# Gated delta-rule and window-pooling branches, merged, projected and normalised

A Trainium2 kernel in raw Bass, and a series of changes to it. Each change is traced through the code, then its result is given.

The kernel normalises 528 token rows, projects them with matmuls whose operands are split into high and low parts, and runs a pooling branch of four groups and a chunked delta-rule branch of eight head pairs. While PE computes the projection windows of one pair, the step function `delta(d, m)` interleaves an earlier pair d on PE, ACT and DVE, and gpsimd runs a loop with one trip per pair. Each pair reuses the same SBUF buffers (`kq`, `cur`, `ts`, `sz`) and the PSUM tensors `pt` and `pg`. gpsimd stores each finished `sz` to the DRAM scratch `y_d`, which later stages load, gate, merge, project and normalise. All order between engines comes from explicit semaphores, whose wait counts grow by a fixed number per pair.

## The inputs

The reference program's inputs, by name, type and shape:

~~~text
x: float32 [1, 512, 2048]
meta_tokens: float32 [16, 2048]
norm_w: float32 [1, 2048]
w_in: float32 [1, 2048, 14368]
conv_w: float32 [1, 4, 6144]
A_log: float32 [1, 16]
dt_bias: float32 [1, 16]
pool_mix: float32 [1, 4, 256, 256]
pool_scale: float32 [1, 1024]
dn_norm_w: float32 [1, 128]
w_pool_out: float32 [1, 1024, 2048]
w_dn_out: float32 [1, 2048, 2048]
w_o: float32 [1, 2048, 2048]
final_norm_w: float32 [2048]
~~~

## The kernel

This version passes the check below. Parts that the changes do not touch are left out, as marked.

~~~python
from contextlib import ExitStack
import concourse.bass as bass
from concourse import mybir
F32 = mybir.dt.float32
F32R = mybir.dt.float32r
ALU = mybir.AluOpType
ACT = mybir.ActivationFunctionType
AX_X = mybir.AxisListType.X
P = 128
D = 2048
SEQ = 512
META = 16
T = SEQ + META
HALF = T // 2
KT = D // P
PW = 1024
GROUPS = 4
GD = PW // GROUPS
WINDOWS = (2, 4, 8, 16)
HEADS = 16
PAIRS = HEADS // 2
HD = 128
DNW = HEADS * HD
TAPS = 4
C = 64
PAD = C - META
NCH = (T + PAD) // C
LEVELS = 6
GC = 3
NG = NCH // GC
EPS = 1e-6
NEG = -3.0e4
COL_U, COL_ZP = 0, PW
COL_Q, COL_K, COL_V, COL_Z = 2 * PW, 2 * PW + DNW, 2 * PW + 2 * DNW, 2 * PW + 3 * DNW
COL_BA = 2 * PW + 4 * DNW
COL_GATE = COL_BA + 2 * HEADS
CW = 256
UK = 8
CP_PAIR0 = 2 * GROUPS
CP_GATE0 = CP_PAIR0 + 4 * PAIRS
NGATE = 2 * D // CW
NCP = CP_GATE0 + NGATE
CI, CI2, CMUP = 0, 128, 192
CLEV = 256
CEPS = CLEV + C * LEVELS
NCONST = CEPS + 1
CU, CONES, CHA, CHB = (NCONST + P * i for i in range(4))
NTILE_CONV = 3 * HEADS
ROW_NORM, ROW_PS, ROW_DN = 2 * NTILE_CONV, 2 * NTILE_CONV + KT, 2 * NTILE_CONV + KT + PW // P
NROW_A, NROW_B = ROW_DN + 1, 2 * NTILE_CONV
BETA, GCUM, NBEG, EG, EDEC, GLA, GLB = range(7)
NKIND = 7
def constants():
# ... lines 54 to 70 left out
    return c
def need(engine, semaphore, value):
    if isinstance(value, int) and value < 1:
        return
    engine.wait_ge(semaphore, value)
def build(nc, x, meta_tokens, norm_w, w_in, conv_w, A_log, dt_bias, pool_mix, pool_scale, dn_norm_w,
          w_pool_out, w_dn_out, w_o, final_norm_w, consts, out):
    gates_d = nc.dram_tensor("gates_scratch", (2 * D, SEQ), F32, kind="Internal").ap()
    y_d = nc.dram_tensor("branch_scratch", (PW + DNW, SEQ), F32, kind="Internal").ap()
    outer = ExitStack()
    with outer:
        def tensors(stack):
            def sb(name, shape, dt=F32):
                return stack.enter_context(nc.sbuf_tensor(name, shape, dt))
            return sb
        def sem(name):
            return outer.enter_context(nc.semaphore(name))
# ... lines 88 to 97 left out
        WORK = 24 * SEQ + 3 * UK * CW
        class Layout:
            def __init__(self):
                self.stack, self.at = ExitStack(), 0
            def tensor(self, name, shape, dt=F32):
                n = 1
                for k in shape:
                    n *= k
                self.at += n
                return self.stack.enter_context(nc.sbuf_tensor(name, [P] + list(shape), dt))
            def skip_to(self, column):
                assert column >= self.at, (column, self.at)
                if column > self.at:
                    self.tensor(f"skip{self.stack_id}_{self.at}", [column - self.at])
            def close(self):
                self.stack.close()
        def layout(number):
            made = Layout()
            made.stack_id = number
            return made
# ... lines 118 to 209 left out
        pj = [outer.enter_context(nc.psum_tensor(f"pj{i}", [P, 2, 512], F32)) for i in range(2)]
        pg = [outer.enter_context(nc.psum_tensor(f"pg{i}", [P, 512], F32)) for i in range(NG)]
        pt = outer.enter_context(nc.psum_tensor("pt", [P, 512], F32))
# ... lines 213 to 223 left out
        ba_tr, ba_tok = sem("ba_tr"), sem("ba_tok")
        tab_act, tab_dve, tab_mid, tab_mm = sem("tab_act"), sem("tab_dve"), sem("tab_mid"), sem("tab_mm")
        zeroed = sem("zeroed")
        hi_done, lo_done, pe_piece, proj_evac = sem("hi_done"), sem("lo_done"), sem("pe_piece"), sem("proj_evac")
        pool_add, pool_step, mix_mm, yp_done, yp_stored = sem("pool_add"), sem("pool_step"), sem("mix_mm"), sem("yp_done"), sem("yp_stored")
        conv_cur, conv_step = sem("conv_cur"), sem("conv_step")
        gate_stored = [sem("gate_stored0"), sem("gate_stored1")]
        silu_done, cur_ready = sem("silu_done"), sem("cur_ready")
        gram_mm, gram_read, gram_sum = sem("gram_mm"), sem("gram_read"), sem("gram_sum")
        norm_sqrt, rkq_ready, decay_exp = sem("norm_sqrt"), sem("rkq_ready"), sem("decay_exp")
        scale_ready, decay_scaled, mq_ready = sem("scale_ready"), sem("decay_scaled"), sem("mq_ready")
        ts_init, b_masked = sem("ts_init"), sem("b_masked")
        vk_tr, vk_tok = sem("vk_tr"), sem("vk_tok")
        x_mm, x_evac, ts_mm, ts_upd = sem("x_mm"), sem("x_evac"), sem("ts_mm"), sem("ts_upd")
        ks_mm, qs_mm, r_ready, tr_mm, vn_ready = sem("ks_mm"), sem("qs_mm"), sem("r_ready"), sem("tr_mm"), sem("vn_ready")
        st_mm, st_upd, qkv_mm, o_inter, o_ready = sem("st_mm"), sem("st_upd"), sem("qkv_mm"), sem("o_inter"), sem("o_ready")
        o_ssq, o_var, o_sqrt, o_rstd, o_fac = sem("o_ssq"), sem("o_var"), sem("o_sqrt"), sem("o_rstd"), sem("o_fac")
        o_scaled, o_tr, y_ready, y_stored = sem("o_scaled"), sem("o_tr"), sem("y_ready"), sem("y_stored")
        pe_gate = sem("pe_gate")
        yraw_tail, yraw_loaded, y_hi, y_lo = sem("yraw_tail"), sem("yraw_loaded"), sem("y_hi"), sem("y_lo")
        hib, lob, peb = sem("hib"), sem("lob"), sem("peb")
        gate_loaded = [sem("gate_loaded0"), sem("gate_loaded1")]
        mg_step, mg_done = sem("mg_step"), sem("mg_done")
        m_hi, m_lo = sem("m_hi"), sem("m_lo")
        hic, loc, pec, c_evac, c_tr, res_done = sem("hic"), sem("loc"), sem("pec"), sem("c_evac"), sem("c_tr"), sem("res_done")
        xres_loaded, fnw_loaded, c_ssq = sem("xres_loaded"), sem("fnw_loaded"), sem("c_ssq")
        fin_sum, fin_sqrt, fin_rstd, fin_done, out_stored = (
            sem("fin_sum"), sem("fin_sqrt"), sem("fin_rstd"), sem("fin_done"), sem("out_stored"))
        TILE_ROWS = [META] + [P] * 4
        TILE_COL = [0] + [META + P * i for i in range(4)]
        def chunk(t, n):
            return t[:, n * C:(n + 1) * C]
        def bc(ap, n):
            return ap.unsqueeze(2).broadcast_to([ap.shape[0], ap.shape[1], n])
        def group(g):
            return slice(GC * g, GC * (g + 1))
        block = outer.enter_context(nc.Block())
        @block.sync
        def _(sp):
            sp.dma_start(cst[:, :], consts[:, 0:NCONST]).then_inc(cst_loaded, 16)
            for i in range(5):
                src = meta_tokens if i == 0 else x[0, (i - 1) * P:i * P, :]
# ... lines 266 to 277 left out
            sp.dma_start(sums[:, :, :], consts[:, CU:CU + 4 * P].rearrange("p (i c) -> p i c", i=4)).then_inc(ba_loaded, 16)
            sp.dma_start(al[:, 0, :], A_log.broadcast_to([P, HEADS])).then_inc(ba_loaded, 16)
            sp.dma_start(al[:, 1, :], dt_bias.broadcast_to([P, HEADS])).then_inc(ba_loaded, 16)
            def load_cp(cp, par, col):
                for h in range(2):
                    need(sp, lo_done, 16 * cp + 4 * h - 20)
                    sp.dma_start(raw[:, 2 * par + h, :, :],
                                 w_in[0, h * UK * P:(h + 1) * UK * P, bass.ds(col, CW)].rearrange("(k p) c -> p k c", p=P)
                                 ).then_inc(raw_loaded[2 * par + h], 16)
# ... lines 287 to 294 left out
            with sp.Fori(0, NGATE // 2) as i:
                load_cp(CP_GATE0 + 2 * i, 0, COL_GATE + i * (2 * CW))
                load_cp(CP_GATE0 + 2 * i + 1, 1, COL_GATE + CW + i * (2 * CW))
            sp.wait_ge(y_stored, 16 * PAIRS)
            sp.wait_ge(yp_stored, 16 * GROUPS)
            y_rows = y_d.rearrange("(k p) t -> p k t", p=P)
            sp.dma_start(yraw[:, 0:22, :], y_rows[:, 0:22, :]).then_inc(yraw_loaded, 16)
            def load_b(jp, first):
                for u in range(3):
                    if not first:
                        need(sp, lob, 24 * jp + 4 * u - 8)
                    w = w_pool_out if u == 0 else w_dn_out
                    r = 0 if u < 2 else UK * P
                    sp.dma_start(rawb[:, u, :, :],
                                 w[0, r:r + UK * P, bass.ds(jp * CW, CW)].rearrange("(k p) c -> p k c", p=P)
                                 ).then_inc(rawb_loaded[u], 16)
# ... lines 311 to 333 left out
            sp.dma_start(xres[:, :, :], x[0].rearrange("(n p) d -> p n d", p=P)).then_inc(xres_loaded, 16)
            sp.dma_start(fnw[:, :], final_norm_w.unsqueeze(0).broadcast_to([P, D])).then_inc(fnw_loaded, 16)
            with sp.Fori(1, D // CW // 2) as i:
                load_c(2 * i, 0, False)
# ... lines 338 to 345 left out
        def _(pe):
            def product(dst, lhs, rhs, start, stop):
                return pe.matmul(dst, lhs, rhs, start=start, stop=stop)
# ... lines 349 to 367 left out
            pe.transpose(pt[:, 0:NROW_A], prow[0:NROW_A, 0, :], cst[0:NROW_A, CI:CI + NROW_A])
            pe.transpose(pt[:, 128:128 + NROW_B], prow[0:NROW_B, 1, :], cst[0:NROW_B, CI:CI + NROW_B]).then_inc(par_tr, 1)
            for i in range(5):
                r = TILE_ROWS[i]
# ... lines 372 to 389 left out
            def no_hook(q):
                return None
            def table_steps(cp, j, q):
                if (cp, j, q) == (0, 1, 0):
                    pe.wait_ge(ba_row, 4)
                    for n in range(NCH):
                        lhs = ba2[0:48, n, :, :].rearrange("p a c -> p (a c)")
                        mm = pe.transpose(pg[2][:, 48 * n:48 * (n + 1)], lhs, cst[0:48, CI:CI + 48])
                    mm.then_inc(ba_tr, 1)
                if (cp, j, q) == (0, 3, 0):
# ... lines 400 to 406 left out
            def pool_windows(g, first):
                for z in range(2):
                    for j in range(4):
                        def hook(q, z=z, j=j):
                            if first:
                                table_steps(z, j, q)
                            if (z, j, q) == (1, 2, 3):
                                pe.wait_ge(mix_loaded, 16 * g + 16)
                                pe.wait_ge(pool_step, 2 * g + 2)
                                need(pe, yp_done, 2 * g)
                                for d in range(2):
                                    for cc in range(2):
                                        mm = product(pg[d][:, 0:SEQ], mixcur[:, cc, d * P:(d + 1) * P],
                                                     pooled[:, cc, :], cc == 0, cc == 1)
                                mm.then_inc(mix_mm, 1)
                        window(2 * g + z, j // 2, j % 2, z == 0, hook)
            pool_windows(0, True)
            with pe.Fori(1, GROUPS) as g:
                pool_windows(g, False)
            def delta(d, m):
                def wait(semaphore, per_pair, count):
                    need(pe, semaphore, d * per_pair + count)
                def alone():
                    pe.sem_inc(pe_gate, 1)
                if 2 <= m <= 4:
                    g = m - 2
                    if g == 0:
                        wait(silu_done, 4, 2)
                        wait(cur_ready, 1, 1)
                        need(pe, y_ready, d * 4)
                        pe.wait_ge(yp_done, 2 * GROUPS)
                        pe.wait_ge(tab_dve, 6)
                    else:
                        wait(gram_read, NG, g)
                    alone()
                    for i in range(GC):
                        n = GC * g + i
                        for hd in range(2):
                            ph = slice(64 * hd, 64 * hd + 64)
                            kk, qq = kq[:, 0, n, hd, :], kq[:, 1, n, hd, :]
                            product(pg[g][ph, 128 * i:128 * (i + 1)].rearrange("p (a c) -> p a c", a=2), kk,
                                    kq[:, :, n, hd, :], True, True)
                            product(pt[ph, C * i:C * (i + 1)], qq, qq, True, True)
                            mm = product(pt[ph, 256 + C * i:256 + C * (i + 1)],
                                         cur[ph, GCUM, n:n + 1].broadcast_to([64, 64]), cst[ph, CI2:CI2 + C], True, True)
                    mm.then_inc(gram_mm, 1)
                if 7 <= m <= 11:
                    rd = m - 7
                    if rd == 0:
                        wait(silu_done, 4, 3)
                        wait(gram_read, NG, NG)
                    else:
# ... lines 459 to 463 left out
                if 9 <= m < 9 + 2 * LEVELS:
                    lv, second = (m - 9) // 2, (m - 9) % 2
                    for g in range(NG):
                        if not second:
                            wait(b_masked, NG * LEVELS, NG * lv + g + 1)
                            if lv == 0:
                                wait(mq_ready, NG, g + 1)
                                wait(ts_init, 1, 1)
                            else:
                                wait(ts_upd, NG * LEVELS, NG * (lv - 1) + g + 1)
                            alone()
                            for i in range(GC):
                                for hd in range(2):
                                    ph = slice(64 * hd, 64 * hd + 64)
                                    mm = product(pg[g][ph, C * i:C * (i + 1)], bm[ph, g, lv % 2, i, :],
                                                 ts[ph, GC * g + i, 0, :], True, True)
                            mm.then_inc(x_mm, 1)
                        else:
                            wait(x_evac, NG * LEVELS, NG * lv + g + 1)
                            alone()
                            for i in range(GC):
                                n = GC * g + i
                                for hd in range(2):
                                    ph = slice(64 * hd, 64 * hd + 64)
                                    product(pg[g][ph, 128 * i:128 * i + C], ts[ph, n, 1, :], xm[ph, n, :], True, True)
                                    mm = product(pg[g][ph, 128 * i + C:128 * (i + 1)], xm[ph, n, :], ts[ph, n, 1, :], True, True)
                            mm.then_inc(ts_mm, 1)
# ... lines 491 to 536 left out
                for b in range(2):
                    if m == 52 + 2 * b:
# ... lines 539 to 541 left out
                        for i in range(4):
                            mm = pe.transpose((pt if b == 0 else pg[0])[:, i * P:(i + 1) * P], oo[:, 4 * b + i, :], ident)
                        mm.then_inc(o_tr, 1)
            def pair_windows(p, d):
                for k in range(4):
                    for j in range(4):
                        def hook(q, k=k, j=j):
                            if d is not None:
                                delta(d, 16 * k + 4 * j + q)
                        window(CP_PAIR0 + 4 * p + k, j // 2, j % 2, k < 3, hook)
# ... lines 552 to 584 left out
            def back(count):
                pe.wait_ge(c_evac, count)
                need(pe, c_ssq, 4 * (count - 1))
                for n in range(4):
                    mm = pe.transpose(pg[0][:, n * P:(n + 1) * P], ot[:, n * P:(n + 1) * P], ident)
                mm.then_inc(c_tr, 1)
# ... lines 591 to 604 left out
            def pair_c(cp, first):
                for j in range(4):
                    window_c(cp, j // 2, j % 2, first)
                    if j == 0 and not first:
                        back(2 * cp)
                    if j == 2:
                        back(2 * cp + 1)
# ... lines 612 to 617 left out
        def target(cp, par, j):
            return (cp, par, j + 2) if j < 2 else (cp + 1, 1 - par, j - 2)
        @block.scalar
        def _(act):
            def copy(dst, src):
                return act.activation(dst, src, ACT.Copy)
            def split_hi(cp, par, j, q):
                c, h = j // 2, j % 2
                if q == 0:
                    if c == 0:
                        act.wait_ge(raw_loaded[2 * par + h], 8 * cp + 16 - 8 * par)
                    need(act, pe_piece, 4 * cp + j - 3)
                copy(wh[:, j, 2 * q:2 * q + 2, :],
                     raw[:, 2 * par + h, 2 * q:2 * q + 2, c * P:(c + 1) * P]).then_inc(hi_done, 1)
            def window(cp, par, j, hook, evac, last=False):
                for q in range(4):
                    if not (last and j >= 2):
                        split_hi(*target(cp, par, j), q)
                    hook(q)
                if j % 2 == 1:
                    act.wait_ge(pe_piece, 4 * cp + j + 1)
                    evac(j // 2)
            def x_hi_part(i):
                r, c0 = TILE_ROWS[i], TILE_COL[i]
                for b in range(4):
                    n = 4 * i + b
                    act.wait_ge(x_f, n + 1)
                    copy(xh[:, 4 * b:4 * b + 4, c0:c0 + r], fst[:, n % 4, :, 0:r]).then_inc(x_hi, 1)
# ... lines 646 to 658 left out
            def nothing(q):
                return None
# ... lines 661 to 676 left out
            def pool_windows(g, first):
                for z in range(2):
                    def evac(c, z=z):
                        if z == 0:
                            need(act, pool_step, 2 * g)
                            copy(ub[:, c, :].rearrange("p (a t) -> p a t", a=2), pj[c][:, :, 0:HALF]).then_inc(proj_evac, 1)
                        else:
                            need(act, yp_done, 2 * g)
                            act.activation(szp[:, c, :], pj[c][:, 0, :], ACT.Silu).then_inc(proj_evac, 1)
                    for j in range(4):
                        hook = (lambda q, z=z, j=j: table_acts(z, j, q)) if first else nothing
                        window(2 * g + z, z, j, hook, evac)
            pool_windows(0, True)
            with act.Fori(1, GROUPS) as g:
                pool_windows(g, False)
            def silu_chunks(dst, src):
                act.activation(dst[:, 0, :, PAD:], src[:, :, 0:META], ACT.Silu)
                act.activation(dst[:, 1:NCH].rearrange("p n h c -> p h n c"),
                               src[:, :, META:T].rearrange("p h (n c) -> p h n c", c=C), ACT.Silu).then_inc(silu_done, 1)
            def delta(d, m):
                def wait(semaphore, per_pair, count):
                    need(act, semaphore, d * per_pair + count)
                if m == 0:
                    wait(conv_step, 4 * 6, 4 * 6)
                    need(act, o_tr, 2 * d)
                    need(act, y_ready, 4 * d)
                    for kk in range(2):
                        silu_chunks(kq[:, kk], stg[:, kk])
                if m == 1:
                    silu_chunks(vch, stg[:, 2])
                    act.wait_ge(proj_evac, 2 * CP_PAIR0 + 8 * d + 8)
                    need(act, y_stored, 16 * d)
                    act.activation(sz[:, :, :], zst[:, :, :], ACT.Silu).then_inc(silu_done, 1)
                if m == 5:
                    wait(gram_sum, 1, 1)
                    act.activation(rkq[:, :, :], norms[:, :, :], ACT.Sqrt, bias=eps).then_inc(norm_sqrt, 1)
                if m == 6:
                    act.activation(dec[:, :, :], dec[:, :, :], ACT.Exp).then_inc(decay_exp, 1)
                if 7 <= m <= 11:
                    rd = m - 7
                    if rd == 0:
                        wait(scale_ready, 1, 1)
                    wait(vk_tr, 5, rd + 1)
                    for i in range(4 * rd, min(4 * rd + 4, 2 * NCH)):
                        src = pt[:, (i % 4) * P:(i % 4 + 1) * P]
                        if i < NCH:
                            act.activation(vtok[:, i, :], src, ACT.Copy, scale=cur[:, BETA, i:i + 1]).then_inc(vk_tok, 1)
                        else:
                            act.activation(ktok[:, i - NCH, :], src, ACT.Copy, scale=sc[:, 2, i - NCH:i - NCH + 1]).then_inc(vk_tok, 1)
                R0 = 9 + 2 * LEVELS
# ... lines 727 to 743 left out
            def pair_windows(p, d):
                for k in range(4):
                    def evac(c, k=k):
                        if k < 3:
                            need(act, conv_step, (p * 6 + 2 * k + c) * 4)
                            if k == 0 and c == 0 and isinstance(p, int) and p == 0:
                                act.wait_ge(zeroed, 3)
                            copy(xin[:, TAPS - 1:].rearrange("p (a t) -> p a t", a=2), pj[c][:, :, 0:HALF]).then_inc(proj_evac, 1)
                        else:
                            copy(zst[:, c, :], pj[c][:, 0, :]).then_inc(proj_evac, 1)
# ... lines 754 to 759 left out
            def gate_evac(i):
                def evac(c):
                    need(act, gate_stored[c], 16 * i)
                    act.activation(gates_sb[c], pj[c][:, 0, :], ACT.Sigmoid).then_inc(proj_evac, 1)
                    act.wait_ge(proj_evac, 2 * CP_GATE0 + 2 * i + c + 1)
                    act.dma_start(gates_d[bass.ds((2 * i + c) * P, P), :], gates_sb[c]).then_inc(gate_stored[c], 16)
                return evac
# ... lines 767 to 776 left out
            def split_b(jp, j, q):
                c, u = j // 3, j % 3
                if q == 0:
                    if c == 0:
                        act.wait_ge(rawb_loaded[u], 16 * jp + 16)
                    need(act, peb, 6 * jp + j - 2)
                copy(bwh[:, u, 2 * q:2 * q + 2, :], rawb[:, u, 2 * q:2 * q + 2, c * P:(c + 1) * P]).then_inc(hib, 1)
            def y_hi_part(k):
                copy(yh[:, k, :], yraw[:, k, :]).then_inc(y_hi, 1)
# ... lines 786 to 810 left out
            def split_c(cp, par, j, q):
                c, h = j // 2, j % 2
                if q == 0:
                    if c == 0:
                        act.wait_ge(rawc_loaded[2 * par + h], 8 * cp + 16 - 8 * par)
                    need(act, pec, 4 * cp + j - 3)
                copy(cwh[:, j, 2 * q:2 * q + 2, :], rawc[2 * par + h][:, 2 * q:2 * q + 2, c * P:(c + 1) * P]).then_inc(hic, 1)
# ... lines 818 to 824 left out
            def squares(count):
                act.wait_ge(res_done, count)
                need(act, c_ssq, 4 * (count - 1))
                for n in range(4):
                    col = (count - 1) * P
                    act.activation(pt[:, n * P:(n + 1) * P], res[:, n, bass.ds(col, P)], ACT.Square,
                                   accum_out=ssp[:, n, bass.ds(count - 1, 1)]).then_inc(c_ssq, 1)
# ... lines 832 to 858 left out
        def _(dve):
            tt = dve.tensor_tensor
            def split_lo(cp, par, j, q):
                c, h = j // 2, j % 2
                dve.wait_ge(hi_done, 16 * cp + 4 * j + q + 1)
                tt(wl[:, j, 2 * q:2 * q + 2, :], raw[:, 2 * par + h, 2 * q:2 * q + 2, c * P:(c + 1) * P],
                   wh[:, j, 2 * q:2 * q + 2, :].bitcast(F32), ALU.subtract).then_inc(lo_done, 1)
            def window(cp, par, j, hook, last=False):
                for q in range(4):
                    if not (last and j >= 2):
                        split_lo(*target(cp, par, j), q)
                    hook(q)
# ... lines 871 to 875 left out
            def x_f_part(i):
                r = TILE_ROWS[i]
                for b in range(4):
                    n = 4 * i + b
                    dve.wait_ge(x_tr, n + 1)
                    if n >= 4:
                        dve.wait_ge(x_lo, n - 3)
                    tt(fst[:, n % 4, :, 0:r], banks[n % 4].rearrange("p (k t) -> p k t", k=4)[:, :, 0:r],
                       bc(normw[:, 4 * b:4 * b + 4], r), ALU.mult).then_inc(x_f, 1)
            for i in range(5):
                r = TILE_ROWS[i]
                dve.wait_ge(x_rms, i + 1)
                dve.reciprocal(stat[0:r, 2, i:i + 1], stat[0:r, 1, i:i + 1]).then_inc(x_rstd, 1)
                dve.wait_ge(x_rstd, i + 1)
                dve.tensor_scalar(xt[0:r, i, :], xt[0:r, i, :], stat[0:r, 2, i:i + 1], None, ALU.mult).then_inc(x_scaled, 1)
                if i >= 1:
                    x_f_part(i - 1)
# ... lines 893 to 895 left out
            def parity(t, e):
                return t[:, :, 32 * e:32 * e + 16].rearrange("p k (b h) -> p k b h", b=2)
# ... lines 898 to 911 left out
            dve.wait_ge(ba_row, 3)
            dve.tensor_copy(ba2[0:48], ba[0:48].rearrange("p (n c) -> p n c", c=C).unsqueeze(2).broadcast_to([48, NCH, 2, C])).then_inc(ba_row, 1)
            def table_dves(z, j, q):
                if (z, j, q) == (0, 1, 0):
# ... lines 916 to 946 left out
                if (z, j, q) == (1, 0, 3):
                    dve.wait_ge(tab_act, 9)
                    dve.scalar_tensor_tensor(table[:, :, NBEG, :], table[:, :, BETA, :], -1.0, table[:, :, EG, :],
                                             ALU.mult, ALU.mult).then_inc(tab_dve, 1)
            steps = [0]
            def pooling(g, c):
                dve.wait_ge(proj_evac, 4 * g + c + 1)
                need(dve, mix_mm, g)
                need(dve, pool_step, 2 * g + c)
                src, lag, n = ub[:, c, :], 1, 0
                while lag < WINDOWS[g]:
# ... lines 958 to 964 left out
                dve.scalar_tensor_tensor(pooled[:, c, :], src[:, META:T], 1.0 / WINDOWS[g], ub[:, c, META:T],
                                         ALU.mult, ALU.subtract).then_inc(pool_step, 1)
            for g in range(GROUPS):
                for z in range(2):
                    for j in range(4):
                        def hook(q, z=z, j=j):
                            if g == 0:
                                table_dves(z, j, q)
                            if q == 0 and (z, j) == (0, 2):
                                pooling(g, 0)
                            if q == 0 and (z, j) == (1, 0):
                                pooling(g, 1)
                        window(2 * g + z, z, j, hook)
                dve.wait_ge(mix_mm, g + 1)
                dve.wait_ge(proj_evac, 4 * g + 4)
                need(dve, yp_stored, 16 * g)
                for d in range(2):
                    dve.scalar_tensor_tensor(yps[:, d, :], pg[d][:, :], pscale[:, 2 * g + d:2 * g + d + 1], szp[:, d, :],
                                             ALU.mult, ALU.mult).then_inc(yp_done, 1)
            def convolve(p, k, c, tap):
                n = (p * 6 + 2 * k + c) * 4
                which = (1, 0, 2)[k]
                acc = stg[:, k, c, :]
                src_tap = (3, 0, 1, 2)[tap]
                w = convcur[:, src_tap, which, c:c + 1]
                if tap == 0:
                    dve.wait_ge(proj_evac, 2 * CP_PAIR0 + 8 * p + 2 * k + c + 1)
                    need(dve, silu_done, p * 4 if k == 2 else p * 4 - 2)
                    dve.wait_ge(conv_cur, p + 1)
                    dve.tensor_scalar(acc, xin[:, src_tap:src_tap + T], w, None, ALU.mult).then_inc(conv_step, 1)
                else:
                    dve.wait_ge(conv_step, n + tap)
                    dve.scalar_tensor_tensor(acc, xin[:, src_tap:src_tap + T], w, acc, ALU.mult, ALU.add).then_inc(conv_step, 1)
            def delta(d, m):
                def wait(semaphore, per_pair, count):
                    need(dve, semaphore, d * per_pair + count)
                if m == 0:
                    need(dve, o_tr, 2 * d)
                    dve.tensor_copy(cur[:, :, :], table[:, bass.ds(d, 1), :, :].rearrange("p a k n -> p (a k) n")).then_inc(cur_ready, 1)
                if 2 <= m <= 4:
                    g = m - 2
                    if g == 0:
                        wait(cur_ready, 1, 1)
                    wait(gram_mm, NG, g + 1)
                    gram = pt[:, 0:GC * C].rearrange("p (n c) -> p n c", c=C)
                    rowg = pt[:, 256:256 + GC * C].rearrange("p (n c) -> p n c", c=C)
                    eye = cst[:, CI2:CI2 + C].unsqueeze(1).broadcast_to([P, GC, C])
                    kk = pg[g][:, 0:GC * 2 * C].rearrange("p (n a c) -> p n a c", a=2, c=C)[:, :, 0, :]
                    tt(ts[:, group(g), 1, :], gram, eye, ALU.mult)
                    tt(ts[:, group(g), 0, :], kk, eye, ALU.mult)
                    tt(dec[:, group(g), :], rowg, bc(cur[:, GCUM, group(g)], C), ALU.subtract).then_inc(gram_read, 1)
                if m == 5:
                    wait(gram_read, NG, NG)
                    mup = cst[:, CMUP:CMUP + C].unsqueeze(1).broadcast_to([P, NCH, C])
                    dve.tensor_reduce(norms[:, :, :], ts[:, :, :, :], AX_X, ALU.add)
                    tt(dec[:, :, :], dec[:, :, :], mup, ALU.min).then_inc(gram_sum, 1)
                if m == 6:
# ... lines 1022 to 1024 left out
                    rk = rkq[:, :, 0]
                    tt(sc[:, 0, :], cur[:, BETA, :], rk, ALU.mult)
                    tt(sc[:, 1, :], cur[:, NBEG, :], rk, ALU.mult)
                    tt(sc[:, 2, :], cur[:, EDEC, :], rk, ALU.mult)
                    dve.tensor_scalar(sc[:, 3, :], rkq[:, :, 1], HD ** -0.5, None, ALU.mult).then_inc(scale_ready, 1)
                if m == 7:
                    wait(decay_exp, 1, 1)
                    tt(dec[:, :, :], dec[:, :, :], bc(rkq[:, :, 0], C), ALU.mult).then_inc(decay_scaled, 1)
                if m == 8:
                    wait(decay_scaled, 1, 1)
                    for g in range(NG):
                        both = dec[:, group(g), :].unsqueeze(2).broadcast_to([P, GC, 2, C])
                        tt(mq[:, group(g), :, :], pg[g][:, 0:GC * 2 * C].rearrange("p (n a c) -> p n a c", a=2, c=C),
                           both, ALU.mult).then_inc(mq_ready, 1)
                if 9 <= m < 9 + 2 * LEVELS:
                    lv, second = (m - 9) // 2, (m - 9) % 2
                    for g in range(NG):
                        if not second:
# ... lines 1043 to 1045 left out
                            tt(xm[:, group(g), :], pg[g][:, 0:GC * C].rearrange("p (n c) -> p n c", c=C),
                               bc(sc[:, 0, group(g)], C), ALU.mult).then_inc(x_evac, 1)
                        else:
                            wait(ts_mm, NG * LEVELS, NG * lv + g + 1)
                            flat = ts[:, group(g), :, :].rearrange("p n a c -> p (n a c)")
                            if lv > 0:
                                wait(ts_upd, NG * LEVELS, NG * (lv - 1) + g + 1)
                            tt(flat, flat, pg[g][:, 0:GC * 2 * C], ALU.subtract).then_inc(ts_upd, 1)
                R0 = 9 + 2 * LEVELS
                if R0 <= m < R0 + 3 * NCH:
                    n, stage = (m - R0) // 3, (m - R0) % 3
                    if stage == 0 and n > 0:
# ... lines 1058 to 1060 left out
                        dve.scalar_tensor_tensor(rr[:, :], pg[0][:, 0:HD], sc[:, 1, n:n + 1], vtok[:, n, :],
                                                 ALU.mult, ALU.add).then_inc(r_ready, 1)
                    if stage == 2:
                        if n < NCH - 1:
# ... lines 1065 to 1067 left out
                            for hd in range(2):
                                if n == 0:
                                    dve.tensor_copy(state[:, hd, :], pg[1 + hd][:, 0:HD]).then_inc(st_upd, 1)
                                else:
                                    dve.scalar_tensor_tensor(state[:, hd, :], state[:, hd, :], cur[:, GLA + hd, n:n + 1],
                                                             pg[1 + hd][:, 0:HD], ALU.mult, ALU.add).then_inc(st_upd, 1)
                        if n > 0:
                            wait(qkv_mm, NCH - 1, n)
                            wait(o_inter, NCH - 1, n)
                            tt(oo[:, n - 1, :], oo[:, n - 1, :], pt[:, 128:128 + HD], ALU.add).then_inc(o_ready, 1)
                if m == 49:
                    rqs = sc[:, 3, 1:NCH]
                    wait(o_ssq, NCH - 1, NCH - 1)
                    tt(oss[:, 1, :], oss[:, 0, :], rqs, ALU.mult).then_inc(o_var, 1)
                    wait(o_var, 2, 1)
                    tt(oss[:, 1, :], oss[:, 1, :], rqs, ALU.mult).then_inc(o_var, 1)
                if m == 50:
                    wait(o_sqrt, 1, 1)
                    dve.reciprocal(oss[:, 3, :], oss[:, 2, :]).then_inc(o_rstd, 1)
                    wait(o_rstd, 1, 1)
                    tt(oss[:, 1, :], oss[:, 3, :], sc[:, 3, 1:NCH], ALU.mult).then_inc(o_fac, 1)
                    wait(o_fac, 1, 1)
                    tt(oo[:, 0:4, :], oo[:, 0:4, :], bc(oss[:, 1, 0:4], HD), ALU.mult).then_inc(o_scaled, 1)
                if m == 51:
                    tt(oo[:, 4:8, :], oo[:, 4:8, :], bc(oss[:, 1, 4:8], HD), ALU.mult).then_inc(o_scaled, 1)
                for b in range(2):
                    if m == 53 + 2 * b:
                        wait(o_tr, 2, b + 1)
                        if b == 0:
                            wait(silu_done, 4, 4)
                        src = (pt if b == 0 else pg[0])[:, :].rearrange("p (n h c) -> p n h c", h=2, c=C)
                        for hd in range(2):
                            part = sz[:, hd, 256 * b:256 * (b + 1)].rearrange("p (n c) -> p n c", c=C)
                            dve.scalar_tensor_tensor(part, src[:, :, hd, :], dnw, part, ALU.mult, ALU.mult).then_inc(y_ready, 1)
            def pair_windows(p, d):
                for k in range(4):
# ... lines 1104 to 1128 left out
            def split_b(jp, j, q):
                c, u = j // 3, j % 3
                dve.wait_ge(hib, 24 * jp + 4 * j + q + 1)
                tt(bwl[:, u, 2 * q:2 * q + 2, :], rawb[:, u, 2 * q:2 * q + 2, c * P:(c + 1) * P],
                   bwh[:, u, 2 * q:2 * q + 2, :].bitcast(F32), ALU.subtract).then_inc(lob, 1)
            def y_lo_part(k):
                dve.wait_ge(y_hi, k + 1)
                tt(yl[:, k, :], yraw[:, k, :], yh[:, k, :].bitcast(F32), ALU.subtract).then_inc(y_lo, 1)
# ... lines 1137 to 1141 left out
            def merge(jp, c):
                dve.wait_ge(peb, 6 * jp + 3 * c + 3)
                dve.wait_ge(gate_loaded[c], 32 * jp + 32)
                for i in range(2):
                    tt(gst[:, c, i, :], gst[:, c, i, :], pj[c][:, i, :], ALU.mult).then_inc(mg_step, 1)
                dve.wait_ge(mg_step, 4 * jp + 2 * c + 2)
                tt(merged[:, bass.ds(2 * jp + c, 1), :].rearrange("p a t -> p (a t)"), gst[:, c, 0, :], gst[:, c, 1, :],
                   ALU.add).then_inc(mg_done, 1)
# ... lines 1150 to 1167 left out
            def split_c(cp, par, j, q):
                c, h = j // 2, j % 2
                dve.wait_ge(hic, 16 * cp + 4 * j + q + 1)
                tt(cwl[:, j, 2 * q:2 * q + 2, :], rawc[2 * par + h][:, 2 * q:2 * q + 2, c * P:(c + 1) * P],
                   cwh[:, j, 2 * q:2 * q + 2, :].bitcast(F32), ALU.subtract).then_inc(loc, 1)
# ... lines 1173 to 1178 left out
            def residual(count):
                dve.wait_ge(c_tr, count)
                if isinstance(count, int) and count == 1:
                    dve.wait_ge(xres_loaded, 16)
                col = (count - 1) * P
                tt(res[:, :, bass.ds(col, P)], pg[0][:, :].rearrange("p (n c) -> p n c", n=4),
                   xres[:, :, bass.ds(col, P)], ALU.add).then_inc(res_done, 1)
            def pair_c(cp, par, first, last=False):
                for j in range(4):
                    for q in range(4):
                        if not (last and j >= 2):
                            split_c(*target(cp, par, j), q)
                        if q == 3 and j == 0 and not first:
                            residual(2 * cp)
                        if q == 3 and j == 2:
                            residual(2 * cp + 1)
# ... lines 1195 to 1208 left out
            for n in range(4):
                if n >= 2:
                    dve.wait_ge(fin_sqrt, n)
                for hf in range(2):
                    part = slice(hf * 1024, (hf + 1) * 1024)
                    if n < 2:
                        dve.scalar_tensor_tensor(res[:, n, part], res[:, n, part], fin[:, 2, n:n + 1], fnw[:, part],
                                                 ALU.mult, ALU.mult).then_inc(fin_done, 1)
                    else:
                        tt(res[:, n, part], res[:, n, part], fnw[:, part], ALU.mult).then_inc(fin_done, 1)
        @block.gpsimd
        def _(pool):
            def mix_load(g):
                need(pool, mix_mm, g)
                pool.dma_start(mixcur[:, :, :], pool_mix[0, bass.ds(g, 1), :, :].rearrange("g (c p) d -> p (g c) d", p=P)
                               ).then_inc(mix_loaded, 16)
            def branch_store(g):
                pool.wait_ge(yp_done, 2 * g + 2)
                pool.dma_start(y_d[bass.ds(g * GD, GD), :].rearrange("(c p) t -> p c t", p=P), yps[:, :, :]).then_inc(yp_stored, 16)
# ... lines 1228 to 1231 left out
                    pool.wait_ge(x_hi, n + 1)
                    pool.tensor_tensor(xl[:, 4 * b:4 * b + 4, c0:c0 + r], fst[:, n % 4, :, 0:r],
                                       xh[:, 4 * b:4 * b + 4, c0:c0 + r].bitcast(F32), ALU.subtract).then_inc(x_lo, 1)
                if i == 3:
                    pool.wait_ge(x_sq, 5)
                    pool.memset(wbh[:, :, :].bitcast(F32), 0.0).then_inc(ba_zero, 1)
                    pool.memset(wbl[:, :, :].bitcast(F32), 0.0).then_inc(ba_zero, 1)
            pool.wait_ge(x_tr, 20)
            mix_load(0)
            branch_store(0)
            with pool.Fori(1, GROUPS) as g:
                mix_load(g)
                branch_store(g)
            pool.wait_ge(yp_stored, 16 * GROUPS)
            pool.wait_ge(proj_evac, 4 * GROUPS)
            pool.memset(xin[:, 0:TAPS - 1], 0.0).then_inc(zeroed, 1)
            pool.memset(kq[:, :, 0, :, 0:PAD], 0.0).then_inc(zeroed, 1)
            pool.memset(vch[:, 0, :, 0:PAD], 0.0).then_inc(zeroed, 1)
            with pool.Fori(0, PAIRS) as d:
                pool.wait_ge(gram_sum, d + 1)
                eye = cst[:, CI2:CI2 + C].unsqueeze(1).broadcast_to([P, 2 * NCH, C])
                pool.tensor_tensor(ts[:, :, :, :].rearrange("p n a c -> p (n a) c"), eye, eye, ALU.mult).then_inc(ts_init, 1)
                for lv in range(LEVELS):
                    for g in range(NG):
                        if lv == 0:
                            pool.wait_ge(mq_ready, d * NG + g + 1)
                        if lv >= 2:
                            pool.wait_ge(x_mm, d * (NG * LEVELS) + NG * (lv - 2) + g + 1)
                        mask = cst[:, CLEV + C * lv:CLEV + C * (lv + 1)].unsqueeze(1).broadcast_to([P, GC, C])
                        pool.tensor_tensor(bm[:, g, lv % 2], mq[:, group(g), 0, :], mask, ALU.mult).then_inc(b_masked, 1)
                pool.wait_ge(y_ready, 4 * d + 4)
                pool.dma_start(y_d[bass.ds(PW + CW * d, CW), :].rearrange("(h e) t -> e h t", e=P), sz[:, :, :]).then_inc(y_stored, 16)
            def gate_load(jp, c, first):
                if first:
                    pool.wait_ge(y_lo, 24)
                    pool.wait_ge(gate_stored[0], 16 * NGATE)
                    pool.wait_ge(gate_stored[1], 16 * NGATE)
                else:
                    pool.wait_ge(mg_done, 2 * jp + c - 1)
                for i in range(2):
                    pool.dma_start(gst[:, c, i, :], gates_d[bass.ds(jp * CW + c * P + i * D, P), :]).then_inc(gate_loaded[c], 16)
            for c in range(2):
                gate_load(0, c, True)
            with pool.Fori(1, D // CW) as jp:
                for c in range(2):
                    gate_load(jp, c, False)
_INS = ["x", "meta_tokens", "norm_w", "w_in", "conv_w", "A_log", "dt_bias", "pool_mix", "pool_scale", "dn_norm_w",
        "w_pool_out", "w_dn_out", "w_o", "final_norm_w"]
def kernel(**inputs):
    import numpy as np
    import concourse.bacc as bacc
# ... lines 1283 to 1286 left out
    args = [nc.dram_tensor(n, a.shape, mybir.dt.from_np(a.dtype), kind="ExternalInput").ap() for n, a in arrays.items()]
    out = nc.dram_tensor("out", (1, SEQ, D), F32, kind="ExternalOutput").ap()
# ... lines 1289 to 1291 left out
~~~

## The check

Each version is built for the chip and then run in the instruction-level simulator with its race detector on. The run must end, and the outputs must be finite and agree with the reference within bounds. A version can fail by a data race (a PSUM bank conflict among them), a semaphore race, a deadlock, NaN or inf, wrong values, a read of memory that it has not written, or a refusal by the build. The simulator fills memory that was never written with NaN and refuses most reads of bytes that still belong to an earlier tile.

## Change 1, to the kernel above

~~~diff
--- before.py
+++ after.py
@@ -239,6 +239,7 @@
         st_mm, st_upd, qkv_mm, o_inter, o_ready = sem("st_mm"), sem("st_upd"), sem("qkv_mm"), sem("o_inter"), sem("o_ready")
         o_ssq, o_var, o_sqrt, o_rstd, o_fac = sem("o_ssq"), sem("o_var"), sem("o_sqrt"), sem("o_rstd"), sem("o_fac")
         o_scaled, o_tr, y_ready, y_stored = sem("o_scaled"), sem("o_tr"), sem("y_ready"), sem("y_stored")
+        work_free = sem("work_free")
         pe_gate = sem("pe_gate")
         yraw_tail, yraw_loaded, y_hi, y_lo = sem("yraw_tail"), sem("yraw_loaded"), sem("y_hi"), sem("y_lo")
         hib, lob, peb = sem("hib"), sem("lob"), sem("peb")
@@ -433,7 +434,6 @@
                     if g == 0:
                         wait(silu_done, 4, 2)
                         wait(cur_ready, 1, 1)
-                        need(pe, y_ready, d * 4)
                         pe.wait_ge(yp_done, 2 * GROUPS)
                         pe.wait_ge(tab_dve, 6)
                     else:
@@ -705,7 +705,6 @@
                 if m == 1:
                     silu_chunks(vch, stg[:, 2])
                     act.wait_ge(proj_evac, 2 * CP_PAIR0 + 8 * d + 8)
-                    need(act, y_stored, 16 * d)
                     act.activation(sz[:, :, :], zst[:, :, :], ACT.Silu).then_inc(silu_done, 1)
                 if m == 5:
                     wait(gram_sum, 1, 1)
@@ -999,7 +998,7 @@
                 def wait(semaphore, per_pair, count):
                     need(dve, semaphore, d * per_pair + count)
                 if m == 0:
-                    need(dve, o_tr, 2 * d)
+                    wait(silu_done, 4, 1)
                     dve.tensor_copy(cur[:, :, :], table[:, bass.ds(d, 1), :, :].rearrange("p a k n -> p (a k) n")).then_inc(cur_ready, 1)
                 if 2 <= m <= 4:
                     g = m - 2
@@ -1247,6 +1246,7 @@
             pool.memset(xin[:, 0:TAPS - 1], 0.0).then_inc(zeroed, 1)
             pool.memset(kq[:, :, 0, :, 0:PAD], 0.0).then_inc(zeroed, 1)
             pool.memset(vch[:, 0, :, 0:PAD], 0.0).then_inc(zeroed, 1)
+            pool.sem_inc(work_free, 1)
             with pool.Fori(0, PAIRS) as d:
                 pool.wait_ge(gram_sum, d + 1)
                 eye = cst[:, CI2:CI2 + C].unsqueeze(1).broadcast_to([P, 2 * NCH, C])
@@ -1261,6 +1261,8 @@
                         pool.tensor_tensor(bm[:, g, lv % 2], mq[:, group(g), 0, :], mask, ALU.mult).then_inc(b_masked, 1)
                 pool.wait_ge(y_ready, 4 * d + 4)
                 pool.dma_start(y_d[bass.ds(PW + CW * d, CW), :].rearrange("(h e) t -> e h t", e=P), sz[:, :, :]).then_inc(y_stored, 16)
+                pool.wait_ge(y_stored, 16 * d + 16)
+                pool.sem_inc(work_free, 1)
             def gate_load(jp, c, first):
                 if first:
                     pool.wait_ge(y_lo, 24)
~~~

The change adds a `work_free` semaphore that gpsimd increments, drops the PE wait on `y_ready` and the ACT wait on `y_stored`, and makes DVE wait on `silu_done` instead of `o_tr`. Two things are to be checked: whether DVE rewrites `cur` only after the previous pair's last reads of it, and whether the Silu writes `sz` only after the previous pair's store has read it.

`cur` is read by PE's gram products (`cur[ph, GCUM, n:n + 1]`), by ACT (`scale=cur[:, BETA, i:i + 1]`) and by DVE itself. Within pair d - 1 DVE has already waited for `gram_mm` of all NG = 3 groups. The new `wait(silu_done, 4, 1)` needs 4d + 1, which ACT's first `silu_chunks` of pair d raises. ACT's reads stand ahead of it on a queue that the Trainium skill (PSUM — Partial Sum Buffer) calls strict FIFO. The copy into `cur` is in order.

For `sz`, gpsimd issues the store of pair d - 1 once `y_ready` reaches 4d, and `y_stored` at 16d is what says that the DMA has finished. ACT's waits in `delta` at `m == 0` and `m == 1` are now `conv_step`, `o_tr` at 2d, `y_ready` at 4d and `proj_evac`. So the count that starts the store also releases ACT. gpsimd waits for `y_stored` and raises `work_free`, but the diff only declares and increments that semaphore. At d = 1 ACT writes `sz[:, :, :]` unordered against pair 0's store, which is a data race.

Verdict: it fails with a data race.

Result: the version failed with a data race.

~~~text
RaceCondition: Single-core race (core 0)
WRITE(sz) without proper synchronization with prior op READ(sz) that updates y_stored to 16, but this WRITE only waited on y_stored >= 0. The prior op is SDMA packets on SWDGE queue 0 (qPoolDynamic) engines 0,1,2,3,4,5,6,7,8,9,10,11,12,13,14,15 (#8 on engine 0).
Prior Instruction I-10293 :  PL DMACopy out=[dt.float32@branch_scratch_set:R[Pool_tmp_10291][[512, 128], [65536, 2], [1, 512]], R64[Pool_bcreg1_lo:Pool_bcreg1_hi]] in=[dt.float32@sz_set:[[1024, 128], [512, 2], [1, 512]], R64[Pool_bcreg1_lo:Pool_bcreg1_hi]] queue=qPoolDynamic mode=Copy oob_is_err=True cce_op=AluOpType.bypass single_packet=False ant_dge_precooked=False  update:S[y_stored]+=16
[cut]
~~~

## Change 2, to the kernel above

~~~diff
--- before.py
+++ after.py
@@ -239,6 +239,7 @@
         st_mm, st_upd, qkv_mm, o_inter, o_ready = sem("st_mm"), sem("st_upd"), sem("qkv_mm"), sem("o_inter"), sem("o_ready")
         o_ssq, o_var, o_sqrt, o_rstd, o_fac = sem("o_ssq"), sem("o_var"), sem("o_sqrt"), sem("o_rstd"), sem("o_fac")
         o_scaled, o_tr, y_ready, y_stored = sem("o_scaled"), sem("o_tr"), sem("y_ready"), sem("y_stored")
+        work_free = sem("work_free")
         pe_gate = sem("pe_gate")
         yraw_tail, yraw_loaded, y_hi, y_lo = sem("yraw_tail"), sem("yraw_loaded"), sem("y_hi"), sem("y_lo")
         hib, lob, peb = sem("hib"), sem("lob"), sem("peb")
@@ -433,7 +434,6 @@
                     if g == 0:
                         wait(silu_done, 4, 2)
                         wait(cur_ready, 1, 1)
-                        need(pe, y_ready, d * 4)
                         pe.wait_ge(yp_done, 2 * GROUPS)
                         pe.wait_ge(tab_dve, 6)
                     else:
@@ -698,14 +698,12 @@
                     need(act, semaphore, d * per_pair + count)
                 if m == 0:
                     wait(conv_step, 4 * 6, 4 * 6)
-                    need(act, o_tr, 2 * d)
-                    need(act, y_ready, 4 * d)
+                    wait(work_free, 1, 1)
                     for kk in range(2):
                         silu_chunks(kq[:, kk], stg[:, kk])
                 if m == 1:
                     silu_chunks(vch, stg[:, 2])
                     act.wait_ge(proj_evac, 2 * CP_PAIR0 + 8 * d + 8)
-                    need(act, y_stored, 16 * d)
                     act.activation(sz[:, :, :], zst[:, :, :], ACT.Silu).then_inc(silu_done, 1)
                 if m == 5:
                     wait(gram_sum, 1, 1)
@@ -999,7 +997,7 @@
                 def wait(semaphore, per_pair, count):
                     need(dve, semaphore, d * per_pair + count)
                 if m == 0:
-                    need(dve, o_tr, 2 * d)
+                    wait(silu_done, 4, 1)
                     dve.tensor_copy(cur[:, :, :], table[:, bass.ds(d, 1), :, :].rearrange("p a k n -> p (a k) n")).then_inc(cur_ready, 1)
                 if 2 <= m <= 4:
                     g = m - 2
@@ -1247,6 +1245,7 @@
             pool.memset(xin[:, 0:TAPS - 1], 0.0).then_inc(zeroed, 1)
             pool.memset(kq[:, :, 0, :, 0:PAD], 0.0).then_inc(zeroed, 1)
             pool.memset(vch[:, 0, :, 0:PAD], 0.0).then_inc(zeroed, 1)
+            pool.sem_inc(work_free, 1)
             with pool.Fori(0, PAIRS) as d:
                 pool.wait_ge(gram_sum, d + 1)
                 eye = cst[:, CI2:CI2 + C].unsqueeze(1).broadcast_to([P, 2 * NCH, C])
@@ -1261,6 +1260,8 @@
                         pool.tensor_tensor(bm[:, g, lv % 2], mq[:, group(g), 0, :], mask, ALU.mult).then_inc(b_masked, 1)
                 pool.wait_ge(y_ready, 4 * d + 4)
                 pool.dma_start(y_d[bass.ds(PW + CW * d, CW), :].rearrange("(h e) t -> e h t", e=P), sz[:, :, :]).then_inc(y_stored, 16)
+                pool.wait_ge(y_stored, 16 * d + 16)
+                pool.sem_inc(work_free, 1)
             def gate_load(jp, c, first):
                 if first:
                     pool.wait_ge(y_lo, 24)
~~~

The change replaces the ACT waits on `o_tr`, `y_ready` and `y_stored` by one on a new gpsimd-incremented `work_free`, drops the PE wait on `y_ready`, and makes DVE wait on `silu_done`. Two things are to be checked: whether every `work_free` count ACT awaits is reachable, and whether the waits left order the previous pair's reads of `pt`, `pg[0]`, `cur` and `sz` before their rewrites.

`wait(work_free, 1, 1)` asks for d + 1, at most 8. gpsimd adds 1 before its loop and 1 at the end of each trip, so the count is d + 1 once trip d - 1 ends. The first increment follows waits on the input stage and the pooling groups (the last two are `yp_stored` 64 and `proj_evac` 16), none on a pair. Trip d - 1 waits on work of pair d - 1: `gram_sum`, `mq_ready`, `x_mm`, `y_ready` at 4d and its own store. DVE raises that `y_ready` at m = 53 and 55 from transposes issued at m = 52 and 54. Every count is reachable.

DVE's reads of `pt` and `pg[0]` raise `y_ready` to 4d; the trip then stores `sz`, waits for `y_stored` at 16d and raises `work_free`. ACT writes `kq` and `sz` only after that, and PE's products that read `kq` precede, in PE's order, the transposes behind `y_ready`. PE writes `pt` and `pg[0]` after `silu_done` 4d + 2, and DVE writes `cur` after 4d + 1, both raised behind ACT's wait. PE's reads of `cur` ended at `gram_mm`; ACT's precede the Silu on a strict FIFO queue (the Trainium skill, PSUM — Partial Sum Buffer).

Verdict: it passes the check.

Result: the version passed the check.

## Change 3, on top of change 2

~~~diff
--- before.py
+++ after.py
@@ -434,6 +434,7 @@
                     if g == 0:
                         wait(silu_done, 4, 2)
                         wait(cur_ready, 1, 1)
+                        need(pe, y_ready, d * 4)
                         pe.wait_ge(yp_done, 2 * GROUPS)
                         pe.wait_ge(tab_dve, 6)
                     else:
@@ -1245,7 +1246,6 @@
             pool.memset(xin[:, 0:TAPS - 1], 0.0).then_inc(zeroed, 1)
             pool.memset(kq[:, :, 0, :, 0:PAD], 0.0).then_inc(zeroed, 1)
             pool.memset(vch[:, 0, :, 0:PAD], 0.0).then_inc(zeroed, 1)
-            pool.sem_inc(work_free, 1)
             with pool.Fori(0, PAIRS) as d:
                 pool.wait_ge(gram_sum, d + 1)
                 eye = cst[:, CI2:CI2 + C].unsqueeze(1).broadcast_to([P, 2 * NCH, C])
~~~

The change restores the PE wait on `y_ready` ahead of the first gram products and removes the `work_free` increment that gpsimd made before its pair loop. Two things are to be checked: whether the `y_ready` count that PE awaits is reached without work that PE has yet to issue, and whether `work_free` can reach `d + 1` while ACT waits for it in `delta` at `m == 0`.

`need(pe, y_ready, d * 4)` is 0 for the first pair. For d >= 1 the count reaches 4d with DVE's four products at m = 53 and 55 of pair d - 1. Those wait for `o_tr`, raised by transposes that PE issued at m = 52 and 54 of that same pair. Nothing PE has yet to issue is needed, so this wait can be met.

`work_free` starts at 0, and its one remaining increment is at the end of gpsimd's trip. At pair 0 ACT's `wait(work_free, 1, 1)` at `m == 0` asks for 0 * 1 + 1 = 1. gpsimd's trip 0 opens with `pool.wait_ge(gram_sum, d + 1)`, a count of 1, so its increment lies behind that. DVE raises `gram_sum` at `m == 5`, but at `m == 0` it takes `wait(silu_done, 4, 1)`, again a count of 1. ACT raises `silu_done` first in `silu_chunks(kq[:, kk], stg[:, kk])`, which stands directly after its own wait. ACT needs gpsimd, gpsimd needs DVE and DVE needs ACT, with all three counts at 0: a deadlock.

Verdict: it deadlocks.

Result: the version deadlocked.

~~~text
DeadlockException: Deadlock detected!
simulate(): machine quiescent with 13 timeline(s) still parked — deadlock:
  Core 0: ACT waits for PL, PL waits for DVE, DVE waits for ACT.
  The program has branches, so an instruction said to be still to come may never run.
  Core 0: ACT is stuck at I-6051 (Activation, kernel.py:694): work_free (Sem193) is 0 and must be >= 1. PL I-10296 (EventSemaphore, just after kernel.py:1262) would add 1, but comes 38 instructions after I-10209, where PL is stuck.
  Core 0: PL is stuck at I-10209 (TensorTensor, kernel.py:1252): gram_sum (Sem159) is 0 and
~~~

## Change 4, on top of change 2

~~~diff
--- before.py
+++ after.py
@@ -434,6 +434,7 @@
                     if g == 0:
                         wait(silu_done, 4, 2)
                         wait(cur_ready, 1, 1)
+                        need(pe, y_ready, d * 4)
                         pe.wait_ge(yp_done, 2 * GROUPS)
                         pe.wait_ge(tab_dve, 6)
                     else:
@@ -698,12 +699,14 @@
                     need(act, semaphore, d * per_pair + count)
                 if m == 0:
                     wait(conv_step, 4 * 6, 4 * 6)
-                    wait(work_free, 1, 1)
+                    need(act, o_tr, 2 * d)
+                    need(act, y_ready, 4 * d)
                     for kk in range(2):
                         silu_chunks(kq[:, kk], stg[:, kk])
                 if m == 1:
                     silu_chunks(vch, stg[:, 2])
                     act.wait_ge(proj_evac, 2 * CP_PAIR0 + 8 * d + 8)
+                    need(act, y_stored, 16 * d)
                     act.activation(sz[:, :, :], zst[:, :, :], ACT.Silu).then_inc(silu_done, 1)
                 if m == 5:
                     wait(gram_sum, 1, 1)
~~~

The change restores the PE wait on `y_ready` and the ACT waits on `o_tr`, `y_ready` and `y_stored`, removes the ACT wait on `work_free`, and keeps DVE's wait on `silu_done`. Two things are to be checked: whether DVE's copy into `cur` follows every read of the previous pair's values, and whether gpsimd's remaining `y_stored` wait and `work_free` increment leave every engine able to proceed.

DVE's copy into `cur` waits for `silu_done` at 4d + 1, raised by ACT's first `silu_chunks` of pair d. Of the readers, PE's gram products of pair d - 1 ended with `gram_mm`, for which DVE waited group by group, 3 per pair. ACT's `scale=cur[:, BETA, i:i + 1]` reads come earlier on ACT's queue, which is strict FIFO (the Trainium skill, PSUM — Partial Sum Buffer). DVE's own reads come ahead of its last products of pair d - 1, which raise `y_ready` to 4d. ACT's Silu also stands behind `y_ready` at 4d, the last products of pair d - 1. The copy follows every one of these reads.

gpsimd's `pool.wait_ge(y_stored, 16 * d + 16)` counts its own stores, 16 each, and d + 1 of them have been issued when it is reached; a store already issued needs no other engine. `work_free` then climbs from 1 to 9, and ACT's wait on it, the only one, is gone. ACT now reaches `sz` through `need(act, y_stored, 16 * d)`, a count that trip d - 1 supplies, and PE's `y_ready` 4d comes from pair d - 1. Every engine proceeds.

Verdict: it passes the check.

Result: the version passed the check.

## Change 5, to the kernel above

~~~diff
--- before.py
+++ after.py
@@ -705,7 +705,6 @@
                 if m == 1:
                     silu_chunks(vch, stg[:, 2])
                     act.wait_ge(proj_evac, 2 * CP_PAIR0 + 8 * d + 8)
-                    need(act, y_stored, 16 * d)
                     act.activation(sz[:, :, :], zst[:, :, :], ACT.Silu).then_inc(silu_done, 1)
                 if m == 5:
                     wait(gram_sum, 1, 1)
~~~

The change removes the ACT wait on `y_stored` that stood before the Silu from `zst` into `sz`. Two things are to be checked: whether DVE's in-place products in `sz` for the previous pair are complete before the Silu writes there, and whether the gpsimd DMA from `sz` to `y_d` for that pair has finished reading by then.

DVE's products `dve.scalar_tensor_tensor(part, src[:, :, hd, :], dnw, part, ALU.mult, ALU.mult)` write `sz` in place, two at m = 53 and two at m = 55, each raising `y_ready` by 1. At `m == 0` of pair d ACT still takes `need(act, y_ready, 4 * d)`, which covers all four products of each of the d earlier pairs. DVE's writes are complete before the Silu.

The store is another matter. gpsimd passes `pool.wait_ge(y_ready, 4 * d + 4)` in trip d - 1 at the same count 4d, and only then issues the DMA that reads `sz[:, :, :]` and adds 16 to `y_stored` on completion. ACT's waits in `delta` before the Silu are `conv_step` at 24d + 24, `o_tr` at 2d, `y_ready` at 4d and `proj_evac`; none counts the store. One event therefore releases both the DMA's read and ACT's path to the write. At d = 1 ACT has waited for 0 of pair 0's 16 increments of `y_stored` when it writes `sz`, so the write races with the store's read.

Verdict: it fails with a data race.

Result: the version failed with a data race.

~~~text
RaceCondition: Single-core race (core 0)
WRITE(sz) without proper synchronization with prior op READ(sz) that updates y_stored to 16, but this WRITE only waited on y_stored >= 0. The prior op is SDMA packets on SWDGE queue 0 (qPoolDynamic) engines 0,1,2,3,4,5,6,7,8,9,10,11,12,13,14,15 (#8 on engine 0).
Prior Instruction I-10292 :  PL DMACopy out=[dt.float32@branch_scratch_set:R[Pool_tmp_10290][[512, 128], [65536, 2], [1, 512]], R64[Pool_bcreg1_lo:Pool_bcreg1_hi]] in=[dt.float32@sz_set:[[1024, 128], [512, 2], [1, 512]], R64[Pool_bcreg1_lo:Pool_bcreg1_hi]] queue=qPoolDynamic mode=Copy oob_is_err=True cce_op=AluOpType.bypass single_packet=False ant_dge_precooked=False  update:S[y_stored]+=16
[cut]
~~~
